# A change to a kernel

A Trainium2 kernel in raw Bass. Each change is traced through the code before it is run; then its result is given, and at the end why.

## The inputs

From the reference program:

~~~python
D_MODEL = 1024
BATCH = 1
SEQ = 512
DEPTH = 2
HEAD_DIM = 64
ROPE_DIMS = HEAD_DIM // 4
ROPE_THETA = 500000.0
Q_BLOCK = 128
CONV_W = 3
CONV_WIDTH = 512
DIFF_HEADS = 4
DIFF_V_DIM = 2 * HEAD_DIM
NSA_HEADS = 8
NSA_GROUPS = 2
NSA_HPG = NSA_HEADS // NSA_GROUPS
CMP_BLOCK = 32
CMP_STRIDE = 16
SEL_BLOCK = 64
SEL_TOPK = 16
N_LOCAL_SEL = 2
WINDOW = 512
PHI_HIDDEN = 128
BRANCH_WIDTH = 512
N_BRANCHES = 3
D_FF = 2816
ALPHA = (2 * DEPTH) ** 0.25
BETA = (8 * DEPTH) ** -0.25
LN_EPS = 1e-5
NEG = -1e30
BIG = 1e30
COL_SIZES = (CONV_WIDTH, CONV_WIDTH, CONV_WIDTH,
             DIFF_HEADS * 2 * HEAD_DIM, DIFF_HEADS * 2 * HEAD_DIM, DIFF_HEADS * DIFF_V_DIM,
             NSA_HEADS * HEAD_DIM, 6 * NSA_GROUPS * HEAD_DIM, N_BRANCHES * NSA_HEADS,
             N_BRANCHES * D_MODEL)
D_IN = sum(COL_SIZES)
SPLIT_POINTS = tuple(int(c) for c in np.cumsum(COL_SIZES)[:-1])
N_MIXERS = 2
N_A_LAYERS = (DEPTH + 1) // 2
N_B_LAYERS = DEPTH // 2
RMS_EPS = 1e-6
def setup_inputs(seed=0):
    out = dict(first_inputs(seed))
    for name, value in second_inputs(seed + 1).items():
        if name != "x":
            out[name + "_2"] = value
    return out
def setup_inputs(seed=0):
    import zlib
    import numpy as np
    out = dict(_drawn_inputs(seed))
    spreads = {}
    factors = {'diff_lambda': 2.957,
     'diff_subln': 6.569,
     'ffn_conv_b': 3.234,
     'a_gate_b_2': 8.0,
     'b_w1_2': 8.0,
     'b_w2_2': 8.0,
     'b_a0_2': 3.055,
     'b_a1_2': 3.023,
     'b_a2_2': 3.154,
     'b_gn_b_2': 8.0,
     'nsa_cmp_pos': 4.416,
     'a_conv_b_2': 3.256,
     'a_b_out_2': 3.48}
    for name, (base, spread) in spreads.items():
        noise = np.random.default_rng([zlib.crc32(name.encode()), seed]).standard_normal(out[name].shape)
        drawn = base * np.exp(spread * noise) if base else spread * noise
        out[name] = __import__('jax').numpy.asarray(drawn.astype(out[name].dtype))
    for name, factor in factors.items():
        out[name] = (out[name] * factor).astype(out[name].dtype)
    return out
~~~

## The kernel

This version passes the check below. Parts that the changes do not touch are left out, as marked.

~~~python
import concourse.bass as bass
from concourse import mybir
from concourse.alu_op_type import AluOpType as ALU
from contextlib import ExitStack
import math
import numpy as np
F32 = mybir.dt.float32
F32R = mybir.dt.float32r
ACT = mybir.ActivationFunctionType
AXX = mybir.AxisListType.X
P = 128
S = 512
D = 1024
KT = D // P
ST = S // P
DEPTH = 2
HD = 64
DH = 4
# ... lines 19 to 22 left out
NCMP = (S - CMP_BLOCK) // CMP_STRIDE + 1
# ... lines 24 to 29 left out
RING = 4
CHUNK = 8 * P
# ... lines 32 to 42 left out
Z_AB, Z_AC, Z_AV, Z_DQ, Z_DK, Z_NQ, Z_KC, Z_VC, Z_KS, Z_KW = 0, 4, 8, 12, 16, 20, 24, 25, 26, 27
# ... lines 44 to 47 left out
ROPE_GROUPS = [(Z_DQ, 0, ((0, 4),)), (Z_DK, 4, ((0, 4),)), (Z_KC, 8, ((0, 1), (2, 4))), (Z_NQ, 11, ((0, 4),))]
ROPE_HALF = 8
# ... lines 50 to 52 left out
for _name, _n in (("conv_a", 12), ("subln", 1), ("ln1_g", 8), ("ln1_b", 8), ("ln2_g", 8), ("ln2_b", 8),
                  ("up_w", 2 * FT * 3), ("up_b", 2 * FT), ("pos", 2 * CMP_BLOCK), ("phi_w2k", P), ("phi_w2v", HD),
                  ("lam", 4 * HD), ("lam_init", 1), ("lam_keep", 1)):
# ... lines 56 to 60 left out
for _name, _n in (("ident", P), ("lane", P), ("maskneg", P), ("mean", P), ("cmask", ST * NCMP),
                  ("cvalid", ST * NCMP), ("cos", S), ("sin", S), ("eps", 1)):
# ... lines 63 to 66 left out
MH, MT = 4, 2
# ... lines 68 to 75 left out
CH = 64
NC = S // CH
RU = NC * KT // QU
SUB = 32
C_LRU_IN, C_LRU_GATE, C_LRU_OUT = 16, 4, 8
C_RKV, C_LORA, C_RWO = 24, 4, 8
# ... lines 82 to 94 left out
B_LORA = B_RWKV + KT
B_V = B_LORA + C_LORA
B_R = B_V + KT
# ... lines 98 to 100 left out
SPLIT_RUNS = ((B_LRU, C_LRU_IN), (B_LRU_OUT, C_LRU_OUT + C_TAIL), (B_RWO, C_RWO + C_TAIL))
# ... lines 102 to 108 left out
NHR = D // HD
P2COL = {}
_at = 0
for _name, _n in (("ln", 2 * 6 * KT), ("mem_norm", KT), ("conv_w", 4 * KT), ("conv_b", KT), ("b_in", 2 * KT),
                  ("gate_b", 2 * KT), ("lam", KT), ("b_out", KT), ("mu", 6 * KT), ("w0", KT), ("a0", KT), ("k_k", KT),
                  ("k_a", KT), ("r_k", KT), ("gn_g", KT), ("gn_b", KT), ("rms_eps", 1), ("gn_eps", 1)):
    P2COL[_name] = (_at, _n)
    _at += _n
# ... lines 117 to 123 stand in the diff
UNITS = [("diff", qi, hp) for qi in range(ST) for hp in range(DH // 2)] + \
        [(b, qi, w) for b in (0, 1) for qi in range(ST) for w in range(HPG // 2)]
NU = len(UNITS)
HEADS_OF = [2 if kind == "diff" else 4 for kind, _, _ in UNITS]
HEADS_BEFORE = [sum(HEADS_OF[:u]) for u in range(NU + 1)]
NHEADS = HEADS_BEFORE[NU]
U_SEL = DH // 2 * ST
U_CS = U_SEL - ST
# ... lines 132 to 135 left out
def build(nc, a, out, stop=None):
    ctx = ExitStack()
    with ctx:
# ... lines 139 to 142 left out
        ps = ctx.enter_context(nc.psum_tensor("ps", [P, 8, 512], F32))
# ... lines 144 to 150 left out
        def over(name, first, n, dt=F32):
            return nc.alloc_sbuf_tensor_at(name, [P, n, S], dt, offset=arena_base + first * S * 4)[:]
        ring, RL = both("ring", [P, RING, CHUNK])
        RHF, RH = both("rounded", [P, RING, CHUNK])
        X, XL = over("X", 0, KT), over("X_lo", 0, KT, F32R)
        AH = over("source_hi", 8, KT, F32R)
        XH, XHF = AH, AH.bitcast(F32)
        Z = over("Z", 16, 28)
        PROB, PT = Z[:, 0:8, :], Z[:, 8:12, :]
        Y, YL = over("Y", 44, 12), over("Y_lo", 44, 12, F32R)
# ... lines 161 to 167 left out
        SWAP = over("SWAP", 68, 2)
# ... lines 169 to 181 left out
        T = over("T", 8, KT)
        N, NL = over("N", 56, KT), over("N_lo", 56, KT, F32R)
# ... lines 184 to 190 left out
        VSG = sb("VSG", [P, ST, VSG_N])
# ... lines 192 to 202 left out
        AM = sb("AM", [P, 2, 4, 4])
        LAM = sb("LAM", [P, 2 * HD + 8])
        MS = sb("MS", [P, 2, ST * DH])
        LE = sb("LE", [P, 2, 2, 2, P + 2])
        def cst(name):
            c, n = CCOL[name]
            return CST[:, c:c + n]
# ... lines 210 to 213 left out
        used = sem("used")
# ... lines 215 to 274 left out
        SPARE = RHF[:].rearrange("p j (e s) -> p (j e) s", e=2)
        VSGF = VSG[:].rearrange("p t n -> p (t n)")
        CSF = CS[:].rearrange("p t h n -> p (t h n)")
        cos0 = CCOL["cos"][0]
        MIX = [[T[:, n, :] for n in range(KT)], [SPARE[:, n, :] for n in range(KT)]]
        TW, TA_, TG = Y[0:HD, 8, :], Y[HD:P, 8, :], Y[:, 10, :]
        AR = over("AR", 8, 2 * KT).rearrange("p (a n) s -> p a n s", a=2)
        BH, KH, VH = Y[:, 0:KT, :], Z[:, 8:16, :], Z[:, 16:24, :]
        G2W = CST[:, cos0:cos0 + D]
        LEF = LE[:].rearrange("p a b c t -> p (a b c t)")
        STAGE = Y[:, 11, :].rearrange("p (i c h t) -> p i c h t", i=2, c=RC, h=2)
        SOLVE = Z[:, 24:28, :].rearrange("p k s -> p (k s)").rearrange("p (i s t) -> p i s t", i=2, s=SUB)
        DIAG = [t.rearrange("p (e n t) -> p e n t", e=2, n=KT)[:, e]
                for t in (VSGF[:, 0:S], VSGF[:, S:2 * S], LEF[:, 0:S], LEF[:, S:2 * S]) for e in range(2)]
        BLOCKS = [Y[:, 8, i * QU * SUB:(i + 1) * QU * SUB].rearrange("p (q t) -> p q t", q=QU) for i in range(4)]
        ZI = Y[:, 9, 0:QU * SUB].rearrange("p (q t) -> p q t", q=QU)
        PU = RS[:].rearrange("p (a q i) -> p a q i", a=2, q=QU)
        YTOK = [SPARE[:, 6, i * QU * HD:(i + 1) * QU * HD].rearrange("p (q i) -> p q i", q=QU) for i in range(2)]
        YSQ = SPARE[:, 7, 0:QU * HD].rearrange("p (q i) -> p q i", q=QU)
        GN1, GN2, GN3 = [SPARE[:, 7, QU * HD + i * QU:QU * HD + i * QU + QU] for i in range(3)]
        LANES = []
        for L in range(2):
            g1, g2, bktok, rest = [(SPARE if L == 0 else Z)[:, i + (0 if L == 0 else 24), :] for i in range(4)]
            LANES.append(dict(
                g1=g1.rearrange("p (q a t) -> p q a t", q=QU, a=2), g2=g2.rearrange("p (q a t) -> p q a t", q=QU, a=2),
                bktok=bktok.rearrange("p (a q c) -> p a q c", a=2, q=QU),
# ... lines 301 to 308 stand in the diff
            c, m = P2COL[name]
            return PAR2[:, c + i:c + (m if n is None else i + n)]
        def cst2(name, i=0, n=None):
            c, m = C2COL[name]
            return CST2[:, c + i:c + (m if n is None else i + n)]
        par2_in = sem("par2_in")
        cst2_in = sem("cst2_in")
        mem_in = sem("mem_in")
# ... lines 317 to 328 left out
        MSQ = Y[:, 0:4, :].rearrange("p t n -> p (t n)").rearrange("p (k s) -> p k s", k=KT)
        MSUM = Y[:, 4, 0:S2]
        MEM_FACTOR, MEM_FACTOR_T = SOLVE_TMP[:, 0:S2], MS[:, 0, 0:2]
# ... lines 332 to 349 left out
        rkv = sem("rkv")
        lora = sem("lora")
        lw = sem("lw")
        la = sem("la")
        kk = {k: sem(f"kk_{k}") for k in ("sum", "root", "cast", "done")}
        cum = sem("cum")
        rw = {k: sem(f"rw_{k}") for k in (
            "lora_a", "g2", "exp", "hat", "gram", "ext", "cut", "out0", "out1", "in", "solved", "back", "diag", "r", "prod", "bonus", "bv", "bias",
            "tr", "tok", "g1", "g1m", "x0", "xd", "xtd", "g2g", "g2m", "z", "zc", "xt1", "xt1c", "sh", "p", "pt", "ut", "utc",
            "y", "yc", "center", "sq", "var", "root", "yn", "yt", "out", "hi", "s", "st")}
# ... lines 360 to 364 left out
        def _(sp):
            for j in range(RING):
                sp.dma_start(ring[:, j, :], a["weights"][j]).then_inc(landed[j], 16)
# ... lines 368 to 370 left out
            sp.dma_start(CST[:], a["cst"]).then_inc(cst_in, 16)
            sp.dma_start(PAR2[:], a["par2"]).then_inc(par2_in, 16)
# ... lines 373 to 382 left out
        def _(pe):
            mm = nc.tensor.matmul
            def arrived(quad, j):
                pe.wait_ge(landed[j], quad * 16 + 16)
# ... lines 387 to 395 left out
            def w(j, k):
                return ring[:, j, k * P:k * P + P]
# ... lines 398 to 445 left out
            def shift(l, i):
                pe.wait_ge(ln["dve"], (l * 2 + i) * LN_DVE + LN_FIRST)
                mm(ps[:, 4, :], cst("mean"), X[:, 0, :], start=True, stop=True).then_inc(ln["sums"], 1)
# ... lines 449 to 571 left out
                    ins = nc.tensor.transpose(ps[:, 6, kv * NB:kv * NB + NB], HB[:, kv, :], cst("ident")[0:NB, 0:NB])
# ... lines 573 to 595 left out
                        ins = nc.tensor.transpose(ps[0:NCMP, 4 + h // 4, (h % 4) * P:(h % 4) * P + P], CS[:, qi, h, :], cst("ident"))
# ... lines 597 to 625 left out
                        ins = nc.tensor.transpose(ps[:, c, t * P:t * P + P], YB[:, t, c, :], cst("ident"))
# ... lines 627 to 708 left out
            def gemm(first, tiles, hi, lo, free, base, src, bank=0, event=None, before=None, skewed=False, second=None, third=None, lanes=RING - 1, late=None):
# ... lines 710 to 715 left out
                if event is not None:
                    other = (bank + RING) % 8
                    for j in range(RING):
                        if j == 1:
                            pe.wait_ge(in_add, IN_AT[event] + 1)
                            mm(ps[:, other + 3, :], cst("mean"), SQX[:, 0, :], start=True, stop=True).then_inc(rms_var, 1)
# ... lines 722 to 847 left out
            for c in range(C_MK):
                if c == 1:
                    rms_spread(6)
                if c == 4:
                    for n in range(KT):
                        pe.wait_ge(rms_sq, 7 * KT + n + 1)
                        ins = mm(ps[:, 0, :], cst("mean"), SQX[:, n, :], start=(n == 0), stop=(n == KT - 1))
                    ins.then_inc(rms_var, 1)
                if c == 6:
                    pe.wait_ge(rms_std, 7)
                mem_keys(B_K1, c, K1_BANKS[c // 2])
            def rkv_tile(first, n, turn, src):
                c = first + n
                pe.wait_ge(rkv, turn + 1)
                arrived(c // RING, c % RING)
                for k in range(KT):
                    ins = mm(ps[:, c % 4, :], w(c % RING, k), src[k], start=(k == 0), stop=(k == KT - 1))
# ... lines 865 to 873 stand in the diff
                    if k == 0:
                        pe.wait_ge(rkv, n + 1)
                        arrived(B_RWKV // RING, n)
                    ins = mm(ps[:, n, :], w(n, k), MIX[0][k], start=(k == 0), stop=(k == KT - 1))
                    if k == KT - 1:
                        ins.then_inc(used, 1)
            for n in range(RING, KT):
                rkv_tile(B_RWKV, n, n, MIX[0])
            QL = B_LORA // RING
            pe.wait_ge(mix, 2 * KT)
            arrived(QL, 0)
            for k in range(KT):
                ins = mm(ps[0:HD, 4, :], ring[:, 0, k * HD:k * HD + HD], MIX[1][k], start=(k == 0), stop=(k == KT - 1))
            ins.then_inc(lora, 1)
            pe.wait_ge(mix, 3 * KT)
            for k in range(KT):
                ins = mm(ps[HD:P, 5, :], ring[:, 0, 512 + k * HD:512 + k * HD + HD], MIX[0][k], start=(k == 0), stop=(k == KT - 1))
            ins.then_inc(used, 1)
            pe.wait_ge(mix, 4 * KT)
            arrived(QL, 1)
            for k in range(KT):
                ins = mm(ps[:, 6, :], w(1, k), MIX[1][k], start=(k == 0), stop=(k == KT - 1))
            ins.then_inc(used, 1)
            pe.wait_ge(cst2_in, 16)
            for n in range(KT):
                pe.wait_ge(rkv, 4 + n + 1)
                ins = head_sums(7, n, VH[:, n, :])
# ... lines 901 to 919 stand in the diff
                    pe.wait_ge(kk["done"], n - 1)
                head_cast(4 + n % 2, n).then_inc(kk["cast"], 1)
            def diagonal_grams(n):
                pe.wait_ge(rw["hat"], n + 1)
                if n >= 1:
                    pe.wait_ge(rw["ext"], n)
                for c in range(RC):
                    for h in range(2):
                        rows, t = slice(h * HD, h * HD + HD), slice(c * P, c * P + P)
                        ins = mm(ps[:, 6 + h, t], BH[rows, n, t], AR[rows, 1, n, t], start=True, stop=True)
                ins.then_inc(rw["gram"], 1)
# ... lines 931 to 937 stand in the diff
                diagonal_grams(n)
            pe.wait_ge(mix, 6 * KT)
            def bonus(n):
                pe.wait_ge(rw["prod"], n + 1)
                if n >= 2:
                    pe.wait_ge(rw["bv"], n - 1)
                mm(ps[:, 4 + n % 2, :], cst2("ones"), TMP[n % 2], start=True, stop=True).then_inc(rw["bonus"], 1)
            for n in range(KT):
                c = B_R + n
                if n < RING:
                    pe.wait_ge(rkv, 2 * KT + n + 1)
                else:
                    pe.wait_ge(rw["r"], n - RING + 1)
                arrived(c // RING, c % RING)
                for k in range(KT):
                    ins = mm(ps[:, c % 4, :], w(c % RING, k), MIX[1][k], start=(k == 0), stop=(k == KT - 1))
# ... lines 954 to 1099 left out
        def _(act):
            av = nc.scalar.activation
            def round_chunk(quad, j):
                act.wait_ge(landed[j], quad * 16 + 16)
                av(RH[:, j, :], ring[:, j, :], ACT.Copy).then_inc(w_hi, 1)
# ... lines 1105 to 1121 left out
            def layer_norm(l, i, bias, following):
# ... lines 1123 to 1128 left out
                av(RS[:, 0:P], QSUM[:, 0:P], ACT.Sqrt, bias=cst("eps")).then_inc(s["act"], 1)
                last_slot(following)
                if at == 2 * DEPTH - 1:
                    act.wait_ge(par2_in, 16)
                    for n in range(KT):
                        act.wait_ge(s["y"], at * KT + n + 1)
                        av(X[:, n, :], X[:, n, :], ACT.Identity, bias=par(bias, n, 1)).then_inc(xr2, 1)
# ... lines 1136 to 1138 left out
                        av(AH[:, n, :], X[:, n, :], ACT.Copy, scale=par2("ln", n, 1)).then_inc(src_hi, 1)
                    av(SQX[:, KT - 1, :], X[:, KT - 1, :], ACT.Square).then_inc(rms_sq, 1)
                else:
                    for n in range(KT):
                        act.wait_ge(s["y"], at * KT + n + 1)
                        av(XH[:, n, :], X[:, n, :], ACT.Identity, bias=par(bias, n, 1)).then_inc(s["hi"], 1)
            act.sem_inc(zc, 4)
            act.sem_inc(mg, 4)
            act.sem_inc(x1pre, 4)
            act.sem_inc(x2pre, 4)
            act.sem_inc(up_c, 4)
            act.sem_inc(up_h, 2)
            for free in (scaled, t_ready, mup_r, rkv):
                act.sem_inc(free, 4)
# ... lines 1153 to 1160 left out
            for l in range(DEPTH):
# ... lines 1162 to 1169 left out
                def pairs(g):
                    first, r0, parts = ROPE_GROUPS[g]
# ... lines 1172 to 1176 left out
                    for h in (0, HD):
                        for a in (0, ROPE_HALF):
                            src, dst = h + a, h + ROPE_HALF - a
                            act.dma_start(PAIR[g % 2][dst:dst + ROPE_HALF, :, :], Z[src:src + ROPE_HALF, first:first + RING, :]).then_inc(rot[g % 2], 16)
# ... lines 1181 to 1189 left out
                for g in range(len(ROPE_GROUPS)):
                    q, first = Z_DQ // RING + g, ROPE_GROUPS[g][0]
                    for j in range(RING):
                        act.wait_ge(used, C + q * RING + (j + 1))
                        ahead(Q + q, j)
                        av(Z[:, first + j, :], ps[:, j, :], ACT.Copy).then_inc(zc, 1)
# ... lines 1196 to 1207 left out
                av(GSIG[:].rearrange("p t b h -> p t (b h)"), VSG[:, :, 2 * P:VSG_N], ACT.Sigmoid).then_inc(gsig, 1)
# ... lines 1209 to 1235 left out
                def gate(g):
                    act.wait_ge(used, C + B_MERGE + g + 1)
                    ahead(Q + (B_MERGE + g) // RING, g % RING)
                    av(GATES[g], ps[:, 7, :], ACT.Sigmoid).then_inc(sg, 1)
                exps(0)
                for u in range(NU):
# ... lines 1242 to 1257 left out
                    if U_SEL + 4 <= u < U_SEL + 8:
                        c = u - (U_SEL + 4)
                        av(YH[c], Y[:, c, :], ACT.Copy).then_inc(y_hi, 1)
                    if u == U_SEL + 8:
                        act.wait_ge(yb_step, l * 4 + 2)
                        av(MS[:, 1, :], MS[:, 0, :], ACT.Sqrt, bias=cst("eps"), scale=1.0 / P).then_inc(yb_step, 1)
# ... lines 1264 to 1316 left out
            def root(i, bank=5, cols=S):
                act.wait_ge(rms_var, i + 1)
                av(RS[:, 0:cols], ps[:, bank, 0:cols], ACT.Sqrt, bias=par2("rms_eps")).then_inc(rms_std, 1)
# ... lines 1320 to 1330 left out
            def squared(i, n, src, **kw):
                if n >= 2:
                    act.wait_ge(out_add, OUT_AT[i] * (KT - 2) + max(1, n - 2))
                av(SQ2[n % 2], src, ACT.Square, **kw).then_inc(rms_sq, 1)
            def out_tiles(first, i, gain, bank=0, bias=None):
                for n in range(KT):
                    if n == KT - 1:
                        root_table()
                    act.wait_ge(used, first + n + 1)
                    o = ps[:, bank + n % RING, :]
                    if bias is None:
                        squared(i, n, o)
                        av(N[:, n, :], o, ACT.Copy, scale=gain[:, n:n + 1]).then_inc(t_ready, 1)
                    else:
                        squared(i, n, o, bias=par2(bias, n, 1))
                        av(N[:, n, :], o, ACT.Identity, scale=gain[:, n:n + 1], bias=GB[:, n:n + 1]).then_inc(t_ready, 1)
                    if n:
                        ahead((first + n) // RING, n % RING)
            def copies(first, tiles, dst, at, done, func=ACT.Copy, cols=S, bias=None, bank=0, split=True, end=None):
                def quad(i):
                    for j in range(RING):
                        act.wait_ge(used, i * RING + (first + j + 1))
# ... lines 1353 to 1355 left out
                        av(dst[:, bass.ds(i * RING + (at + j), 1), :], ps[:, bank + j:bank + j + 1, 0:cols], func, **kw).then_inc(done, 1)
# ... lines 1357 to 1360 left out
            def rounded(hi, src, ready, base):
                for n in range(KT):
                    act.wait_ge(ready, base + n + 1)
                    av(hi[:, n, :], src[:, n, :], ACT.Copy).then_inc(src_hi, 1)
            def tail(l):
# ... lines 1366 to 1389 left out
                def exps(qi):
# ... lines 1391 to 1393 left out
                    for h in range(MH):
                        ins = av(MP[:, qi % 2, h, :], ps[:, 2 * (qi % 2) + h // 2, (h % 2) * S2:(h % 2) * S2 + S2], ACT.Exp,
                                 bias=AM[:, qi % 2, 1, h:h + 1], scale=(MT * P) ** -0.5, accum_out=AM[:, qi % 2, 2, h:h + 1])
# ... lines 1397 to 1462 left out
            def lru_tiles(*tiles):
                for n in tiles:
                    act.wait_ge(scaled, 4 + n + 1)
                    av(Z[:, n, :], Z[:, n, :], ACT.Gelu_apprx_tanh if n < KT else ACT.Identity, bias=par2("b_in", n, 1)).then_inc(lru_in, 1)
            for c in range(C_LRU_IN):
# ... lines 1468 to 1476 left out
                if c == 2:
                    act.wait_ge(rms_sq, 2 * KT)
                    for n in range(KT):
                        av(MN[:, n, :], MN[:, n, :], ACT.Copy, scale=par2("mem_norm", n, 1)).then_inc(mem_hi, 1)
# ... lines 1481 to 1489 left out
                if c == 13:
                    act.wait_ge(rms_var, 2)
                    av(MEM_FACTOR, ps[:, 5, 0:S2], ACT.Sqrt, bias=par2("rms_eps"))
                    av(MEM_FACTOR_T, ps[:, 5, S2:S2 + 2], ACT.Sqrt, bias=par2("rms_eps")).then_inc(rms_std, 1)
                    av(JUNK[:], par2("rms_eps"), ACT.Sigmoid)
            def lru_gates(c):
                act.wait_ge(used, B_LRU + C_LRU_IN + c + 1)
                for b in range(4):
                    n = (c // 2) * 4 + b
                    av((T if c % 2 else Y)[:, n, :], ps[:, 4 * ((c + 1) % 2) + b, :], ACT.Sigmoid,
                       bias=par2("gate_b", (c % 2) * KT + n, 1)).then_inc(lru_gate, 1)
# ... lines 1501 to 1505 left out
            for half in range(2):
# ... lines 1507 to 1510 left out
                for n in tiles:
                    av(Z[:, 8 + n, :], Y[:, n, :], ACT.Tanh, scale=LRU[:, 2, n:n + 1]).then_inc(lru_ea, 1)
# ... lines 1513 to 1515 left out
                for n in tiles:
                    av(N[:, n, :], Y[:, n, :], ACT.Exp, scale=LRU[:, 1, n:n + 1]).then_inc(lru_ea, 1)
                    av(Y[:, n, :], Y[:, n, :], ACT.Exp, scale=LRU[:, 3, n:n + 1]).then_inc(lru_ea, 1)
                if half:
                    lru_out_high(2, 3)
                for n in tiles:
                    act.wait_ge(lru_dve, KT + 8 * half + n % 4 + 1)
                    av(Z[:, 8 + n, :], Z[:, 8 + n, :], ACT.Sqrt).then_inc(lru_m, 1)
# ... lines 1524 to 1529 left out
            out_tiles(B_LRU_OUT, 2, gain(0, 1), bias="b_out")
            root(2, 5, P)
            tail(0)
            act.dma_start(CST2[:, 0:NCST2], a["cst2"]).then_inc(cst2_in, 16)
# ... lines 1534 to 1536 left out
            root(7, 0)
            act.wait_ge(mq, 8)
            act.dma_start(D3, KEYS1).then_inc(keys_moved, 16)
            for n in range(KT):
                act.wait_ge(used, B_RWKV + n + 1)
                o = ps[:, n % RING, :]
                av(KH[:, n, :], o, ACT.Copy)
                av(AR[:, 1, n, :], o, ACT.Copy, scale=par2("k_k", n, 1))
                av(VH[:, n, :], o, ACT.Square, scale=par2("k_k", n, 1)).then_inc(rkv, 1)
            act.wait_ge(landed[3], B_LORA // RING * 16 + 16)
            av(G2W, ring[:, 3, :], ACT.Copy).then_inc(rw["g2"], 1)
            act.wait_ge(lora, 1)
            av(TW, ps[0:HD, 4, :], ACT.Tanh).then_inc(la, 1)
            act.wait_ge(used, B_LORA + 1)
            av(TA_, ps[HD:P, 5, :], ACT.Copy).then_inc(la, 1)
# ... lines 1552 to 1568 stand in the diff
                av(MID[:, 1:3, n, :], MID[:, 1:3, n, :], ACT.Exp, scale=-K0)
                if n >= 4:
                    act.wait_ge(rw["hat"], n - 3)
                av(Z[:, 24 + n % 4, :], N[:, n, :], ACT.Exp, scale=K0)
                av(N[:, n, :], N[:, n, :], ACT.Exp, scale=-K0)
                if n >= 2:
                    act.wait_ge(rw["hat"], n - 1)
                av(Y[:, 8 + n % 2, :], Y[:, n, :], ACT.Identity, scale=par2("k_a", n, 1), bias=GB[:, n:n + 1]).then_inc(rw["exp"], 1)
            def values(n):
                act.wait_ge(used, B_V + n + 1)
                av(VH[:, n, :], ps[:, (B_V + n) % 4, :], ACT.Copy).then_inc(rkv, 1)
            def diagonal(n):
# ... lines 1581 to 1583 left out
                for h in range(2):
                    for b in range(P // SUB):
                        rows = slice(b * SUB, b * SUB + SUB)
                        ins = av(STAGE[rows, n % 2, :, h, :], ps[rows, 6 + h, :].rearrange("p (c t) -> p c t", c=RC)[:, :, rows], ACT.Copy)
# ... lines 1588 to 1590 left out
            act.wait_ge(la, 3 + KT)
            act.wait_ge(keys_moved, 16)
            def solve_in(i):
                for j in range(2):
                    act.wait_ge(rw[f"out{j}"], (i + 1) * KT // 4 * 16)
                for c in range(RC):
                    act.dma_start(SOLVE[c * P // RC:(c + 1) * P // RC, i].rearrange("p s t -> p (s t)"),
                                  D1[4 * i:4 * i + 4, c].rearrange("n h (b s) t -> n (h b) (s t)", b=P // SUB)).then_inc(rw["in"], 16)
# ... lines 1599 to 1614 left out
            def diagonals(i):
# ... lines 1616 to 1618 left out
                for c in range(NC):
                    for h in range(2):
                        act.dma_start(DIAG[c][h * HD:h * HD + HD, QU * i:QU * i + QU, :],
                                      D2[i, c // 2, :, h, c % 2 * CH:c % 2 * CH + CH].rearrange("n p t -> p n t")).then_inc(rw["diag"], 16)
            def bias(n):
                act.wait_ge(rw["bv"], n + 1)
                av(N[:, n, :], N[:, n, :], ACT.Identity, bias=par2("gn_b", n, 1)).then_inc(rw["bias"], 1)
# ... lines 1626 to 1641 left out
            def below_copied(u):
                B, o, n0, t = unit(u)
                act.wait_ge(rw["z"], u + 1)
                for b in (0, HD):
                    rows = slice(b + SUB, b + HD)
# ... lines 1647 to 1670 left out
            def output_root(u):
                act.wait_ge(rw["var"], u + 1)
                av(GN3, GN2, ACT.Sqrt, bias=par2("gn_eps"), scale=1.0 / HD).then_inc(rw["root"], 1)
# ... lines 1674 to 1721 left out
        def _(dve):
# ... lines 1723 to 1726 left out
            def layer_norm(l, i, gain, bias, done, each):
# ... lines 1728 to 1731 left out
                def low(n):
                    if at == 2 * DEPTH - 1:
                        dve.wait_ge(src_hi, HI0 + SRC["lru_in"] + n + 1)
                        stt(NL[:, n, :], X[:, n, :], par2("ln", n, 1), XHF[:, n, :], ALU.mult, ALU.subtract).then_inc(src_lo, 1)
                    else:
                        dve.wait_ge(s["hi"], at * KT + n + 1)
                        stt(XL[:, n, :], X[:, n, :], par(bias, n, 1), XHF[:, n, :], ALU.add, ALU.subtract).then_inc(done, each)
# ... lines 1739 to 1853 left out
            v.tensor_copy(MASK[:, 0:P], cst("ident"))
            v.tensor_copy(MASK[:, P:2 * P], cst("maskneg")).then_inc(const_r, 1)
            for l in range(DEPTH):
# ... lines 1857 to 1863 left out
                v.tensor_reduce(LAM[:, 2 * HD:2 * HD + 2], LAM[:, 0:2 * HD].rearrange("p (a d) -> p a d", a=2), AXX, ALU.add).then_inc(lam_step, 1)
# ... lines 1865 to 1880 left out
                def turn(g):
                    first, r0, parts = ROPE_GROUPS[g]
# ... lines 1883 to 1893 left out
                for kv in range(2):
                    for half in range(2):
                        p0 = PCOL["pos"][0] + kv * CMP_BLOCK + half * CMP_STRIDE
                        for g in range(NG):
                            for odd in range(2):
                                r = slice(odd * HD, odd * HD + HD)
                                src = Z[r, Z_KC + kv, :] if g == odd else SWAP[r, kv, :]
                                src = src.rearrange("p (n e two) -> p n e two", e=8, two=2)[:, half:half + NCMP, :, odd]
# ... lines 1902 to 1927 left out
                def compressed_maxima():
                    v.tensor_reduce(CM[:, 0, :], csf, AXX, ALU.max)
                    dve.drain()
                    tt(csf, csf, CM[:, 0, :].unsqueeze(2).to_broadcast([P, ST * NH, NCMP]), ALU.subtract).then_inc(cs_step, 1)
# ... lines 1932 to 1943 left out
                def compressed_output(qi):
                    dve.wait_ge(cs_av, l * ST + qi + 1)
                    tt(YC[:, qi], ps[:, 6, :].rearrange("p (h d) -> p h d", h=NH),
                       CM[:, 3, qi * NH:qi * NH + NH].unsqueeze(2).to_broadcast([P, NH, HD]), ALU.mult).then_inc(cs_out, 1)
                factors(l, 0)
                maxima(l, 1)
                for u in range(NU):
# ... lines 1951 to 1962 left out
                    if u == U_SEL + 4:
                        dve.wait_ge(yb_step, l * 4 + 1)
                        v.tensor_reduce(MS[:, 0, :], SCR[:, 0:4, :].rearrange("p t (h d) -> p (t h) d", h=DH), AXX, ALU.add).then_inc(yb_step, 1)
# ... lines 1966 to 1969 left out
                    if u == U_SEL + 9:
# ... lines 1971 to 1974 left out
                        tt(ybf, ybf, MS[:, 1, :].unsqueeze(2).to_broadcast([P, ST * DH, P]), ALU.mult).then_inc(yb_step, 1)
# ... lines 1976 to 2039 left out
            def residual(i, lo=None):
# ... lines 2041 to 2043 left out
                for t in range(KT + 1):
# ... lines 2045 to 2048 left out
                    if t < KT:
                        dve.drain()
                        tt(X[:, t, :], X[:, t, :], N[:, t, :], ALU.add).then_inc(xr2, 1)
# ... lines 2052 to 2065 left out
            def tail(l):
# ... lines 2067 to 2080 left out
                for qi in range(ST):
# ... lines 2082 to 2087 left out
                    tt(p, p, AM[:, qi % 2, 3, :].unsqueeze(2).to_broadcast([P, MH, S2]), ALU.mult).then_inc(m_p, 1)
# ... lines 2089 to 2095 left out
                for h in range(2):
                    U = B + B_MFF + h * (C_HUP + C_HDN)
                    def up(i, bank):
                        for j in range(RING):
                            dve.wait_ge(used, i * RING + (U + j + 1))
                            stt(RELU[:, j, :], ps[:, bank + j, :], 0.0, RS[:], ALU.max, ALU.mult).then_inc(mup_r, 1)
# ... lines 2102 to 2110 left out
                for n in range(KT):
                    dve.wait_ge(used, B + C_TAIL - C_HDN + 2 * n + 2)
                    tt(N[:, n, :], PART[:, n, :], ps[:, n % 4, :], ALU.add).then_inc(t_ready, 1)
# ... lines 2114 to 2126 left out
            def mem_keys(first, dst, bank):
                for i in range(C_MK // 2):
                    dve.wait_ge(used, first + 2 * i + 2)
                    tt(dst[:, 2 * i:2 * i + 2, :], ps[:, bank[i], :].rearrange("p (k s) -> p k s", k=2),
                       MEM_FACTOR.unsqueeze(1).to_broadcast([P, 2, S2]), ALU.mult).then_inc(mq, 1)
            lru_scaled(0, 1, 2, 3)
            dve.wait_ge(rms_sq, 2 * KT)
            v.tensor_reduce(MSUM, MSQ.rearrange("p k s -> p s k"), AXX, ALU.add).then_inc(mem_y, 1)
# ... lines 2135 to 2184 left out
            for half in range(2):
# ... lines 2186 to 2191 left out
                for n in tiles:
                    dve.wait_ge(lru_ea, 12 * half + 4 + 2 * (n % 4) + 1)
                    stt(Z[:, 8 + n, :], N[:, n, :], 1.0, Z[:, 8 + n, :], ALU.add, ALU.mult).then_inc(lru_dve, 1)
                if half:
                    lru_low(2)
                for n0 in (4 * half, 4 * half + 2):
# ... lines 2198 to 2203 left out
                    for n in pair:
                        dve.wait_ge(lru_ea, 12 * half + 4 + 2 * (n % 4) + 2)
                        v.tensor_tensor_scan(Z[:, 16 + n, :], Y[:, n, :], T[:, n, :], 0.0, ALU.mult, ALU.add)
# ... lines 2207 to 2219 left out
            def mixed(m, mu, n):
                stt(MIX[m % 2][n], Y[:, n, :], par2("mu", mu * KT + n, 1), N[:, n, :], ALU.mult, ALU.add).then_inc(mix, 1)
            ts(GB[:], par2("k_a"), -1.0, 1.0, ALU.mult, ALU.add)
            inverse_root(7)
            for n0 in range(0, KT, 2):
                for n in (n0, n0 + 1):
                    stt(N[:, n, :], X[:, n, :], gain(1, 0)[:, n:n + 1], RS[:], ALU.mult, ALU.mult)
                dve.drain()
                for n in (n0, n0 + 1):
                    tt(Y[:, n, 1:S], N[:, n, 0:S - 1], N[:, n, 1:S], ALU.subtract)
                    ts(Y[:, n, 0:1], N[:, n, 0:1], -1.0, None, ALU.mult)
# ... lines 2231 to 2239 stand in the diff
                    dve.wait_ge(lora, 1)
                elif m >= 2:
# ... lines 2242 to 2248 stand in the diff
                t = TMP[n % 2]
                v.tensor_tensor_scan(t, cst2("reset"), N[:, n, :], 0.0, ALU.mult, ALU.add)
                dve.drain()
                t4 = t.rearrange("p (c t) -> p c t", c=NC)
                v.tensor_copy(MID[:, 0:2, n, :], t4[:, :, CH // 2 - 1].unsqueeze(1).to_broadcast([P, 2, NC]))
# ... lines 2254 to 2265 stand in the diff
                k, a, b = KH[:, n, :], AR[:, 1, n, :], BH[:, n, :]
                dve.wait_ge(kk["cast"], n + 1)
                tt(a, a, ps[:, 4 + n % 2, :], ALU.mult).then_inc(kk["done"], 1)
                dve.wait_ge(rw["exp"], n + 1)
                tt(k, k, Y[:, 8 + n % 2, :], ALU.mult)
                dve.drain()
                tt(b, b, a, ALU.mult)
                tt(k, k, Z[:, 24 + n % 4, :], ALU.mult)
                dve.drain()
                a4, e4 = [x.rearrange("p (c t) -> p c t", c=NC) for x in (a, N[:, n, :])]
                stt(a4[:, :, 1:CH], a4[:, :, 1:CH], -1.0, e4[:, :, 0:CH - 1], ALU.mult, ALU.mult)
                stt(a4[:, :, 0], a4[:, :, 0], -1.0, MID[:, 0, n, :], ALU.mult, ALU.mult)
                tt(b, b, Z[:, 24 + n % 4, :], ALU.mult).then_inc(rw["hat"], 1)
            def r_hat(n):
                dve.wait_ge(used, B_R + n + 1)
                tt(AR[:, 0, n, :], ps[:, (B_R + n) % 4, :], N[:, n, :], ALU.mult).then_inc(rw["r"], 1)
# ... lines 2282 to 2284 left out
                stt(TMP[n % 2], AR[:, 0, n, :], par2("r_k", n, 1), KH[:, n, :], ALU.mult, ALU.mult).then_inc(rw["prod"], 1)
            def bonus_value(n):
                dve.wait_ge(rkv, 4 + KT + n + 1)
                dve.wait_ge(rw["bonus"], n + 1)
                tt(N[:, n, :], VH[:, n, :], ps[:, 4 + n % 2, :], ALU.mult).then_inc(rw["bv"], 1)
            def solve(i, first, end):
                m = SOLVE[:, i]
                for s in range(first, end):
# ... lines 2293 to 2295 left out
                    rows, cols = SUB - 1 - s, s + 1
# ... lines 2297 to 2319 left out
            def masked(u, bank, ready, mask, dst, done):
# ... lines 2321 to 2323 left out
                tt(B[dst], ps[:, o + bank, :].rearrange("p (q a t) -> p q a t", q=QU, a=2), m, ALU.mult).then_inc(rw[done], 1)
# ... lines 2325 to 2339 left out
            def variance(u):
                dve.wait_ge(rw["sq"], u + 1)
                v.tensor_reduce(GN2, YSQ, AXX, ALU.add).then_inc(rw["var"], 1)
            def normed(u):
                y = YTOK[u % 2]
                dve.wait_ge(rw["root"], u + 1)
# ... lines 2346 to 2348 left out
            def gated(u):
                B, o, n0, t, c = unit(u)
                dve.wait_ge(rw["bias"], n0 + QU)
# ... lines 2352 to 2368 left out
            def state(u):
# ... lines 2370 to 2374 left out
                tt(st, st, MID[:, 2, n0:n0 + QU, c:c + 1].to_broadcast([P, QU, HD]), ALU.mult).then_inc(rw["st"], 1)
            def state_in(u):
                B, o, n0, t, c = unit(u)
                tt(B["sh"], STATE[:, n0:n0 + QU, :], MID[:, 1, n0:n0 + QU, c:c + 1].to_broadcast([P, QU, HD]), ALU.mult).then_inc(rw["sh"], 1)
# ... lines 2379 to 2417 left out
        def _(pool):
            def remainder(split, j):
                pool.wait_ge(w_hi, split + 1)
                nc.gpsimd.tensor_tensor(RL[:, j, :], ring[:, j, :], RH[:, j, :].bitcast(F32), ALU.subtract).then_inc(w_lo, 1)
# ... lines 2422 to 2434 left out
            for n in range(KT):
                pool.wait_ge(rw["ext"], n + 1)
                d = STAGE[:, n % 2].rearrange("p c h t -> p (c h) t")
                nc.gpsimd.tensor_tensor(d, d, cst2("upper").unsqueeze(1).to_broadcast([P, 2 * RC, SUB]), ALU.mult).then_inc(rw["cut"], 1)
# ... lines 2439 to 2441 left out
            for u in range(RU):
# ... lines 2443 to 2459 left out
                for b in range(P // SUB):
                    rows, at = slice(b * SUB, b * SUB + SUB), b % 2 * SUB
# ... lines 2462 to 2464 left out
            first, n = SPLIT_RUNS[2]
# ... lines 2466 to 2512 left out
    return np.concatenate([part[n] for n in PCOL], axis=1)
def second_weights(i):
    lin = lambda w: _chunks(_blocks(w, KT))
    zeros = lambda n: np.zeros((n, P, CHUNK), np.float32)
    def rows(w):
        return [_rows(w[:, h * 512:h * 512 + 512]) for h in range(2)]
    def tail(l):
# ... lines 2520 to 2522 left out
        first, second = rows(kv[:, D:])
# ... lines 2524 to 2534 left out
def second_params(i):
    f = np.float32
    part = {
# ... lines 2538 to 2540 left out
        "w0": _cols(i["b_w0_2"]), "a0": _cols(i["b_a0_2"]), "k_k": _cols(i["b_k_k_2"]), "k_a": _cols(i["b_k_a_2"]),
        "r_k": _cols(i["b_r_k_2"]), "gn_g": _cols(i["b_gn_g_2"]), "gn_b": _cols(i["b_gn_b_2"]),
        "rms_eps": np.full((P, 1), RMS_EPS, f), "gn_eps": np.full((P, 1), GN_EPS, f),
    }
    return np.concatenate([part[n] for n in P2COL], axis=1)
def second_constants():
    f = np.float32
    k = np.arange(P)
    r, c = k[:, None], k[None, :]
    b, t = np.arange(SUB)[None], np.arange(CH)[None]
    part = {
# ... lines 2552 to 2558 stand in the diff
    f = np.float32
    pos = np.arange(S, dtype=f)
    inv = (np.float32(500000.0) ** (-np.arange(0, 16, 2, dtype=f) / f(16))).astype(f)
    ang = (pos[:, None] * inv[None, :]).astype(f)
    cos, sin = np.ones((P, S), f), np.zeros((P, S), f)
    for h in range(2):
        for d in range(8):
            a0, a1 = h * HD + d, h * HD + 8 + d
            cos[a0], cos[a1] = np.cos(ang[:, d]), np.cos(ang[:, d])
            sin[a0], sin[a1] = -np.sin(ang[:, d]), np.sin(ang[:, d])
    t = np.arange(S).reshape(ST, P).T[:, :, None]
    valid = (np.arange(NCMP) * CMP_STRIDE + CMP_BLOCK - 1)[None, None, :] <= t
    k = np.arange(P)
    part = {
        "ident": np.eye(P, dtype=f), "lane": np.zeros((P, P), f), "maskneg": np.where(k[None, :] > k[:, None], f(NEG), f(0)),
        "mean": np.full((P, P), 1.0 / D, f), "cmask": np.where(valid, f(0), f(NEG)).reshape(P, -1),
        "cvalid": valid.astype(f).reshape(P, -1), "cos": cos, "sin": sin, "eps": np.full((P, 1), LN_EPS, f),
    }
    return np.concatenate([part[n] for n in CCOL], axis=1).astype(f)
# ... lines 2578 to 2595 left out
~~~

## The check

Each version is built for the chip and then run in the instruction-level simulator with its race detector on. The run must end, and the outputs must be finite and agree with the reference within bounds. A version can fail by a data race, a semaphore race, a deadlock, NaN or inf, wrong values, a read of memory that it has not written, or a refusal by the build. The simulator fills memory that was never written with NaN and refuses most reads of bytes that still belong to an earlier tile.

## Change 1, to the kernel above

~~~diff
--- before.py
+++ after.py
@@ -117,7 +117,7 @@
 NPAR2 = _at
 C2COL = {}
 _at = 0
-for _name, _n in (("mask1", 2 * CH), ("mask2", 2 * CH), ("upper", SUB), ("lower", SUB), ("reset", S), ("ones", P), ("sel", 2 * NHR - 2)):
+for _name, _n in (("mask1", 2 * CH), ("mask2", 2 * CH), ("upper", SUB), ("lower", SUB), ("reset", S), ("ones", P), ("sel", NHR + 30)):
     C2COL[_name] = (_at, _n)
     _at += _n
 NCST2 = _at
@@ -301,8 +301,7 @@
                 vtok=rest[:, 0:QU * HD].rearrange("p (q c) -> p q c", q=QU), xt=rest[:, QU * HD:2 * QU * HD].rearrange("p (q t) -> p q t", q=QU),
                 x0=BLOCKS[L], xd=BLOCKS[2 + L],
                 sh=CSF[:, L * QU * HD:(L + 1) * QU * HD].rearrange("p (q i) -> p q i", q=QU)))
-        ROWS = VSGF[0:NHR, 0:S]
-        CAST = LE[:].rearrange("p a b c t -> p (a b c t)")[0:NHR, 0:D]
+        ROWS = VSGF[:, 0:P]
         TMP = [RS[:], over("TMP", 72, 1)[:, 0, :]]
         STATE = PAR[:, 0:KT * HD].rearrange("p (n i) -> p n i", n=KT)
         def par2(name, i=0, n=None):
@@ -865,9 +864,16 @@
                 ins.then_inc(used, 1)
             def head_sums(bank, n, src):
                 o = NHR - 2 - 2 * n
-                return mm(ps[0:NHR, bank, :], cst2("sel", o, NHR), src, start=(n == 0), stop=(n == KT - 1))
+                for b in range(ST):
+                    ins = mm(ps[b * 32:b * 32 + 32, bank, 0:P], cst2("sel", o, 32), src[:, b * P:b * P + P], start=(n == 0), stop=(n == KT - 1))
+                return ins
             def head_cast(bank, n):
-                return mm(ps[:, bank, :], CAST[:, n * P:n * P + P], ROWS, start=True, stop=True)
+                for b in range(ST):
+                    for e in range(2):
+                        own = b * 32 + 2 * n + e
+                        ins = mm(ps[e * HD:e * HD + HD, bank, b * P:b * P + P], cst("ident")[:, own:own + 1].to_broadcast([P, HD]), ROWS,
+                                 start=True, stop=True)
+                return ins
             for k in range(KT):
                 pe.wait_ge(mix, k + 1)
                 for n in range(RING):
@@ -901,19 +907,31 @@
             ins.then_inc(kk["sum"], 1)
             arrived(QL, 2)
             pe.wait_ge(la, 3)
-            pe.wait_ge(kk["root"], 1)
-            for n in range(KT):
-                if n >= 4:
-                    pe.wait_ge(lw, n - 3)
-                    pe.wait_ge(la, 3 + n - 3)
-                mm(ps[:, n % 4, :], ring[0:HD, 2, n * P:n * P + P], TW, start=True, stop=True).then_inc(lora, 1)
-                ins = mm(ps[:, 4 + n % 4, :], ring[HD:P, 2, n * P:n * P + P], TA_, start=True, stop=True)
-                ins.then_inc(rw["lora_a"] if n < KT - 1 else used, 1)
+            def lora_tiles(first, end):
+                for n in range(first, end):
+                    if n >= 3:
+                        pe.wait_ge(lw, n - 2)
+                        pe.wait_ge(la, 3 + n - 2)
+                    mm(ps[:, 1 + n % 3, :], ring[0:HD, 2, n * P:n * P + P], TW, start=True, stop=True).then_inc(lora, 1)
+                    ins = mm(ps[:, 4 + n % 3, :], ring[HD:P, 2, n * P:n * P + P], TA_, start=True, stop=True)
+                    ins.then_inc(rw["lora_a"] if n < KT - 1 else used, 1)
+            def first_value(first, end):
+                for k in range(first, end):
+                    ins = mm(ps[:, B_V % 4, :], w(B_V % RING, k), MIX[0][k], start=(k == 0), stop=(k == KT - 1))
+                return ins
+            lora_tiles(0, 3)
             pe.wait_ge(mix, 5 * KT)
+            pe.wait_ge(rkv, KT + 1)
+            arrived(B_V // RING, B_V % RING)
+            first_value(0, 3)
+            lora_tiles(3, 5)
+            first_value(3, 5)
+            lora_tiles(5, KT)
+            pe.wait_ge(rw["g2"], 1)
+            first_value(5, 6).then_inc(used, 1)
+            first_value(6, KT).then_inc(used, 1)
             pe.wait_ge(lw, KT)
             pe.wait_ge(la, 3 + KT)
-            pe.wait_ge(rw["g2"], 1)
-            pe.sem_inc(used, 1)
             pe.wait_ge(kk["root"], 2)
             def kk_cast(n):
                 if n >= 2:
@@ -931,7 +949,8 @@
             kk_cast(0)
             kk_cast(1)
             for n in range(KT):
-                rkv_tile(B_V, n, KT + n, MIX[0])
+                if n > 0:
+                    rkv_tile(B_V, n, KT + n, MIX[0])
                 if n < 3:
                     kk_cast(2 * n + 2)
                     kk_cast(2 * n + 3)
@@ -1552,17 +1571,17 @@
             act.wait_ge(used, B_LORA + 2)
             av(TG, ps[:, 6, :], ACT.Sigmoid).then_inc(la, 1)
             act.wait_ge(kk["sum"], 1)
-            av(ROWS, ps[0:NHR, 7, :], ACT.Sqrt).then_inc(kk["root"], 1)
+            av(ROWS, ps[:, 7, 0:P], ACT.Sqrt).then_inc(kk["root"], 1)
             av(JUNK[:], par2("rms_eps"), ACT.Sigmoid)
             act.wait_ge(mix, 6 * KT)
             for n in range(KT):
                 act.wait_ge(lora, 2 + n)
-                av(N[:, n, :], ps[:, n % 4, :], ACT.Sigmoid, bias=par2("w0", n, 1)).then_inc(lw, 1)
+                av(N[:, n, :], ps[:, 1 + n % 3, :], ACT.Sigmoid, bias=par2("w0", n, 1)).then_inc(lw, 1)
                 if n < KT - 1:
                     act.wait_ge(rw["lora_a"], n + 1)
                 else:
                     act.wait_ge(used, B_LORA + 3)
-                av(Y[:, n, :], ps[:, 4 + n % 4, :], ACT.Sigmoid, bias=par2("a0", n, 1)).then_inc(la, 1)
+                av(Y[:, n, :], ps[:, 4 + n % 3, :], ACT.Sigmoid, bias=par2("a0", n, 1)).then_inc(la, 1)
             def exps(n):
                 act.wait_ge(cum, n + 1)
                 av(MID[:, 0, n, :], MID[:, 0, n, :], ACT.Exp, scale=K0)
@@ -2231,9 +2250,6 @@
                 dve.drain()
                 for n in (n0, n0 + 1):
                     mixed(0, 2, n)
-            def heads_channels():
-                own = cst("ident")[0:NHR, 0:NHR].unsqueeze(2).to_broadcast([NHR, NHR, HD])
-                v.tensor_copy(CAST.rearrange("p (h c) -> p h c", h=NHR), own)
             mem_keys(B_K1, KEYS1, K1_BANKS)
             for m, mu in enumerate((1, 4, 5, 3, 0), 1):
                 if m == 3:
@@ -2242,7 +2258,6 @@
                     dve.wait_ge(used, {2: B_LORA, 4: B_LORA + 1, 5: B_LORA + 2}[m])
                 for n in range(KT):
                     mixed(m, mu, n)
-            heads_channels()
             dve.wait_ge(cst2_in, 16)
             def decay(n):
                 dve.wait_ge(lw, n + 1)
@@ -2254,12 +2269,12 @@
                 tt(MID[:, 2, n, :], t4[:, :, CH - 1], t4[:, :, CH // 2 - 1], ALU.subtract)
                 tt(N[:, n, :].rearrange("p (c t) -> p c t", c=NC), t4, t4[:, :, CH // 2 - 1:CH // 2].to_broadcast([P, NC, CH]),
                    ALU.subtract).then_inc(cum, 1)
-            decay(0)
-            decay(1)
             dve.wait_ge(kk["root"], 1)
             ts(ROWS, ROWS, 1e-12, None, ALU.max)
             dve.drain()
             v.reciprocal(ROWS, ROWS).then_inc(kk["root"], 1)
+            decay(0)
+            decay(1)
             for n in range(KT):
                 if n + 2 < KT:
                     decay(n + 2)
@@ -2552,7 +2567,7 @@
         "mask1": np.concatenate([r % CH <= t, np.ones((P, CH))], axis=1), "mask2": np.concatenate([r % CH <= t, r % CH < t], axis=1),
         "upper": r % SUB < b, "lower": r % SUB >= b, "reset": np.tile((np.arange(S) % CH != 0)[None], (P, 1)),
         "ones": r // HD == c // HD,
-        "sel": np.arange(2 * NHR - 2)[None] - (NHR - 2) == r // HD,
+        "sel": np.arange(NHR + 30)[None] - (NHR - 2) == r // HD,
     }
     return np.concatenate([part[n].astype(f) for n in C2COL], axis=1)
 def constants():
~~~

### Trace

1. The hunks, in order.
 - `"sel"` grows from `2 * NHR - 2` = 30 to `NHR + 30` = 46 columns. NCST2 goes from 990 to 1006 (128+128+32+32+512+128+46).
 - `ROWS` becomes `VSGF[:, 0:P]`; `CAST` (on LE) goes.
 - `head_sums`: four M=32 matmuls into bank 7. `head_cast`: eight M=64 matmuls with a broadcast `ident` column.
 - PE: the wait on `kk["root"]` 1 goes. Lora tiles use banks 1+n%3 and 4+n%3. `first_value` is spread between them, and `pe.sem_inc(used, 1)` is replaced by an increment on a matmul.
 - The loop skips `rkv_tile(B_V, 0, ...)`.
 - ACT: square root over `ps[:, 7, 0:P]`, with the new lora banks.
 - DVE: `heads_channels` goes, and the ROWS inversion moves ahead of `decay(0)`.
 - Host: `sel` is built 46 wide.

2. `sel` values. The host sets column j to 1 where j - 14 == r // 64. With o = 14 - 2n, output row m gets weight 1 where m - 2n == r // 64, so rows 2n and 2n+1 receive the two heads. At n=0, o=14 and the slice is 14:46, which exactly reaches the end. At n=3 it is 8:40; at n=7 it is 0:32. No slice overruns. The largest live row is 15; rows 16 to 31 of every block are summed from zeros and written as 0.

3. Does CST2 hold the extra 16 columns? Its allocation is left out. The load is `CST2[:, 0:NCST2], a["cst2"]`, and host and device both give `sel` the width `NHR + 30`. Growth is 64 bytes a partition; no total can be formed from the printed lines.

4. Sums in bank 7. For block b the output is `ps[b*32:b*32+32, 7, 0:P]`: quadrants 0, 1, 2, 3, the same columns. Four accumulation groups are open at once in one bank. Does `start=(n == 0)` of block 1 erase block 0's bits? The Trainium skill's PSUM page says that the clear covers the bank times the quadrants written, so each block clears only its own. Different column tiles may share a bank, and all four are full-row (K=128), so the row-tile conflict does not arise. Start partition 96 is one of the four positions that the TensorE page lists (0/32/64/96). After n=7 all 128 partitions by 128 columns are written. The returned last matmul carries the `kk["sum"]` increment, and matmuls complete in order. ACT's `ps[:, 7, 0:P]` therefore reads written data only.

5. Inversion. ROWS gets square roots; unused rows get 0, then `ALU.max` with 1e-12, then a reciprocal of 1e12. That is finite, and multiplied by 0 in the cast it stays 0. `dve.drain()` stands between the two DVE steps. Row 32b+2n+e holds the factor for head 2n+e, token block b.

6. Cast. `own = b*32 + 2n + e`: n=0,b=0,e=0 gives 0; n=3,b=2,e=1 gives 71; n=7,b=3,e=1 gives 111, inside `ident`. The stationary operand is that column repeated 64 times, so every output row equals ROWS[own, t]. Output partitions are e*64..e*64+63 and columns b*128..b*128+127. Eight trips fill the bank, [128, 512]. Each `start=True` clears bits, not data, and nothing accumulates across blocks. Is a step-0 stationary operand legal? Partitions come from dim 0 with its normal step; the later dim has step 0. The TensorE page limits the column step for fast weight load only, and 0 lies in that range. No printed line refuses it, though the builder's own check is not visible. The `then_inc` is on the last of the eight, as DVE's `dve.wait_ge(kk["cast"], n + 1)` needs.

7. `ident` while the cast runs: G2W takes CST columns of cos and sin (1024 = D), after `ident`, so the ACT copy does not touch it. ROWS against DIAG: DIAG also lies over VSGF columns, but DIAG is DMA output of the solve, downstream of every `rw["hat"]`, hence of every cast. The old ROWS covered columns 0:512 at the same time; the new one needs partitions 16 to 127 too. VSG's other aliases, if any, are in left-out lines.

8. Removed PE wait on root 1. It ordered lora tile 3 (old bank 7) after ACT's square root read. New tiles use 4+n%3, that is 4, 5, 6. The next bank 7 write is `diagonal_grams` at 6+h, behind `pe.wait_ge(kk["root"], 2)`. Closed.

9. Lora rotation. Tiles 0,1,2 use banks 1,2,3 and 4,5,6. Banks 4 to 6 were read by TW, TA_ and TG, covered by `la` ≥ 3. Banks 1 to 3 held receptance-phase tiles whose last `rkv` value, 4+8=12, was awaited by `head_sums` at n=7. Tile 3 reuses banks 1 and 4 and waits lw ≥ 1, la ≥ 4: exactly ACT's trip 0. Tile 5 waits lw ≥ 3; tile 7 waits lw ≥ 5, la ≥ 8, trip 4. ACT reads 1+n%3 with `lora` ≥ 2+n, where TW's matmul gave the first count, and 4+n%3 after its own wait on `rw["lora_a"]` ≥ n+1 (`used` ≥ B_LORA+3 at n=7). Agreed.

10. `first_value`. `B_V = B_LORA + C_LORA`, and the passing code has tile n of B_RWKV in bank n and lane n, so B_V%4 = 0: bank 0, lane 0. Lora no longer touches bank 0. Its waits are `mix` 5*KT (MIX[0] of m=4) and rkv ≥ 9, already 12. Lane 0's lora chunk was released by the `ps[HD:P, 5, :]` group (used = B_LORA+1), so `arrived` can be met. The SP refill lines are left out. The pieces k = 0..2, 3..4, 5, 6..7 keep start at 0 and stop at 7; the intervening matmuls use other banks, so bank 0's bits survive.

11. `used` counts. Lora tile 7 gives B_LORA+3, which ACT awaits at its last trip. After `rw["g2"]`, `first_value(5, 6)` gives B_LORA+4, releasing lane 3, whose G2W copy is done. `first_value(6, KT)` gives B_V+1, what `values(0)` awaits. Tile n=1 then uses bank 1 after lw ≥ KT; tile 4 returns to bank 0 with rkv ≥ 13, which is `values(0)`. No count is lost or doubled, and PE is the printed incrementer throughout.

12. Deadlock? DVE now waits on root 1 before `decay(0)`. ACT reaches the square root after TG, needing used ≥ B_LORA+2 and the sums; neither needs a decay. PE's `mix` 5*KT needs used ≥ B_LORA+1 on DVE, and m=5 needs B_LORA+2; both come before `head_sums`. ACT's `mix` 6*KT precedes DVE's root wait. Lora tile 3 needs ACT trip 0 only. No cycle.

13. Overwrites by earlier starts: `values(0)` writes VH[:, 0], read by `head_sums`; the matmul that raises used to B_V+1 is later on PE, and matmuls complete in order. `r_hat` writes AR[:, 0] over T only after used ≥ B_R+n+1, past every MIX[0] reader. `decay` does not touch ROWS.

14. No fault is found. The riskiest new access is the shared bank 7 with four open groups, closed by the per-quadrant clear in step 4. Next comes the broadcast stationary operand with outputs at partition 96, where a builder refusal is the remaining risk. Forecast: the version builds, runs and agrees with the reference.

Verdict before the run: it passes the check (chance of passing: 77 in 100).

### Result

The version passed the check. It also gave the right result on a Trainium2 chip.

## Why change 1 passed

A near version failed with a semaphore race:

~~~text
SemaphoreRace: SP (I-24486) waits for semaphore $104 used >= 447, which can be met by PE (I-11077) (incremented it to 447) and also by PE (I-11077) (incremented it to 447), PE (I-11079) (incremented it to 448), PE (I-11082) (incremented it to 449): on hardware the wait may pass after either.
~~~

From that version to this one:

~~~diff
--- before.py
+++ after.py
@@ -303,6 +303,4 @@
                 sh=CSF[:, L * QU * HD:(L + 1) * QU * HD].rearrange("p (q i) -> p q i", q=QU)))
         ROWS = VSGF[:, 0:P]
-        CAST = LE[:].rearrange("p a b c t -> p (a b c t)")[:, 0:D]
-        OWN = MS[:, 1, 0:NHR]
         TMP = [RS[:], over("TMP", 72, 1)[:, 0, :]]
         STATE = PAR[:, 0:KT * HD].rearrange("p (n i) -> p n i", n=KT)
@@ -872,6 +870,8 @@
             def head_cast(bank, n):
                 for b in range(ST):
-                    rows = slice(b * 32, b * 32 + 32)
-                    ins = mm(ps[:, bank, b * P:b * P + P], CAST[rows, n * P:n * P + P], ROWS[rows, :], start=True, stop=True)
+                    for e in range(2):
+                        own = b * 32 + 2 * n + e
+                        ins = mm(ps[e * HD:e * HD + HD, bank, b * P:b * P + P], cst("ident")[:, own:own + 1].to_broadcast([P, HD]), ROWS,
+                                 start=True, stop=True)
                 return ins
             for k in range(KT):
@@ -929,6 +929,6 @@
             lora_tiles(5, KT)
             pe.wait_ge(rw["g2"], 1)
-            pe.sem_inc(used, 1)
-            first_value(5, KT).then_inc(used, 1)
+            first_value(5, 6).then_inc(used, 1)
+            first_value(6, KT).then_inc(used, 1)
             pe.wait_ge(lw, KT)
             pe.wait_ge(la, 3 + KT)
@@ -2251,8 +2251,4 @@
                 for n in (n0, n0 + 1):
                     mixed(0, 2, n)
-            def heads_channels():
-                v.tensor_reduce(OWN, cst("ident").rearrange("p (b h) -> p h b", b=ST)[:, 0:NHR, :], AXX, ALU.add)
-                dve.drain()
-                v.tensor_copy(CAST.rearrange("p (h c) -> p h c", h=NHR), OWN.unsqueeze(2).to_broadcast([P, NHR, HD]))
             mem_keys(B_K1, KEYS1, K1_BANKS)
             for m, mu in enumerate((1, 4, 5, 3, 0), 1):
@@ -2263,5 +2259,4 @@
                 for n in range(KT):
                     mixed(m, mu, n)
-            heads_channels()
             dve.wait_ge(cst2_in, 16)
             def decay(n):
~~~

The easiest place to break is the count on `used` after the last lora tile. SP's refills wait on it, and an increment that such a wait does not count must be ordered after the wait or after the increments that it counts.

The near version had `pe.sem_inc(used, 1)` after `pe.wait_ge(rw["g2"], 1)`, then `first_value(5, KT).then_inc(used, 1)`. The first is a standalone sequencer increment. The lora tile's increment just before it and the value increment just after it ride on matmuls. The message says that SP's wait for 447 can be met by PE (I-11077) alone, or with PE increments to 448 and 449: which count means which release was not pinned. The message prints ids and counts, no code lines, but the ids fit the printed order: the `rw["g2"]` wait would be I-11078, the `sem_inc` I-11079, and the k = 5, 6 and 7 matmuls I-11080 to I-11082.

Now `first_value(5, 6).then_inc(used, 1)` puts the middle increment on a matmul. The Trainium skill's PSUM page separates sequencer instructions, which wait only for dispatch of earlier work, from engine-attached updates, which fire on completion; its TensorE page says matmuls complete in program order. So lora tile 7, the k = 5 matmul and the k = 7 matmul raise `used` in that order. The k = 5 matmul follows the `rw["g2"]` wait, so it still releases lane 3 only after the G2W copy.

The old kernel's `sem_inc` was separated from lora tile 7's increment by waits on `lw` and `la`, met only after lora tile 7 was read. The other lines that differ between the near version and this one change the cast and raise no count of `used`.

The trace in hindsight. The forecast was right. Step 11 decided it: "No count is lost or doubled, and PE is the printed incrementer throughout" is true, but it does not say what orders the middle increment after lora tile 7's, which is what the near version lacked; step 1 only notes that the `sem_inc` became an increment on a matmul. Step 14 ranked other risks first.

Step 8 holds: bank 7's next write is behind `kk["root"]` 2. Step 9 misnames the tiles in banks 1 to 3: they are the B_RWKV tiles that ACT copies to KH, not receptance tiles, which come later at B_R; its counts stand. Step 7's "downstream of every `rw["hat"]`" says more than the printed lines show, since `solve_in(0)` takes only tiles 0 to 3 of D1; the casts are still earlier, because PE issues `kk_cast(7)` before `diagonal_grams(2)`. Step 4's sums and step 6's `own` values 0, 71 and 111 recount correctly.

Steps 3, 7 and 10 rested on left-out lines: CST2's allocation, other VSG aliases, the SP refills. The result settles these for this program in the simulator and gave right values on the chip, as it does the step-0 stationary operand and outputs at partitions 0 and 64. Step 14's "outputs at partition 96" belongs to the sums, not to "the broadcast stationary operand", whose outputs start at 0 or 64.

To carry over. When a standalone PE `sem_inc` sits between matmul-attached increments of the same semaphore, check, for each wait that counts only the earlier increments, that the `sem_inc` is ordered after that wait or after those increments, for example by a PE wait on the earlier matmul's completion, and that the later increments are ordered likewise; otherwise attach it to a matmul placed after the needed wait.
